# A change to a kernel

A Trainium2 kernel in raw Bass. Each change is traced through the code before it is run; then its result is given, and at the end why.

## The inputs

From the reference program:

~~~python
D_MODEL = 1024
BATCH = 1
SEQ = 256
DEPTH = 1
GLA_HEADS = 4
GLA_DK = 128
GLA_DV = 128
GLA_RANK = 16
GLA_TAU = 16.0
GLA_CHUNK = 16
DIL_PATTERNS = ((128, 1), (512, 4), (2048, 16))
DIL_GROUPS = 3
DIL_HEADS = 4
DIL_DH = 128
DIL_BLOCK = 128
N_GROUPS = 4
EXPERTS_PER_GROUP = 8
N_EXPERTS = N_GROUPS * EXPERTS_PER_GROUP
TOP_K = 2
D_EXPERT = 512
MOE_BLOCK = 128
EPS = 1e-6
GLA_QK_W = GLA_HEADS * GLA_DK
GLA_V_W = GLA_HEADS * GLA_DV
DIL_W = DIL_HEADS * DIL_DH
SPLIT_SIZES = (GLA_QK_W, GLA_QK_W, GLA_V_W, GLA_V_W, GLA_RANK) + (DIL_W,) * (3 * DIL_GROUPS)
IN_COLS = sum(SPLIT_SIZES)
SPLIT_POINTS = tuple(int(v) for v in np.cumsum(SPLIT_SIZES)[:-1])
ALIBI_SLOPES = tuple(2.0 ** (-8.0 * (i + 1) / (DIL_GROUPS * DIL_HEADS)) for i in range(DIL_GROUPS * DIL_HEADS))
DEPTH_2 = 2
HEAD_DIM = 64
A_HEADS = D_MODEL // 256
B_HEADS = D_MODEL // 256
C_HEADS = D_MODEL // 128
A_WIDTH = A_HEADS * HEAD_DIM
B_WIDTH = B_HEADS * HEAD_DIM
C_WIDTH = C_HEADS * HEAD_DIM
def setup_inputs(seed=0):
    out = dict(first_inputs(seed))
    for name, value in second_inputs(seed + 1).items():
        if name != "x":
            out[name + "_2"] = value
    return out
def setup_inputs(seed=0):
    import zlib
    import numpy as np
    out = dict(_drawn_inputs(seed))
    spreads = {}
    factors = {'dil_k_norm_g': 4.219,
     'b_branch_gate': 4.479,
     'b_router_group': 8.0,
     'rw_k_k_2': 4.023,
     'router_b_2': 2.765}
    for name, (base, spread) in spreads.items():
        noise = np.random.default_rng([zlib.crc32(name.encode()), seed]).standard_normal(out[name].shape)
        drawn = base * np.exp(spread * noise) if base else spread * noise
        out[name] = jnp.asarray(drawn.astype(out[name].dtype))
    for name, factor in factors.items():
        out[name] = (out[name] * factor).astype(out[name].dtype)
    return out
~~~

## The kernel

This version passes the check below. Parts that the changes do not touch are left out, as marked.

~~~python
import collections
import itertools
from contextlib import ExitStack
import numpy as np
import concourse.bass as bass
from concourse import mybir
F32 = mybir.dt.float32
I32 = mybir.dt.int32
F32R = mybir.dt.float32r
ALU = mybir.AluOpType
ACT = mybir.ActivationFunctionType
AX = mybir.AxisListType.X
P = 128
S = 256
NT = S // P
D = 1024
KC = D // P
# ... lines 18 to 48 left out
RAW, HIGH = 9, 5
# ... lines 50 to 54 left out
BAR = DFF // 2
# ... lines 56 to 59 left out
TOGETHER = 4
assert RAW * PIECE == SLOTS * SLOT
class Arena:
    def __init__(self, flat):
        self.flat, self.at = flat, 0
    def take(self, *shape):
        n = int(np.prod(shape))
        view = self.flat[:, self.at:self.at + n]
        self.at += n
        assert self.at <= self.flat.shape[1], (self.at, self.flat.shape)
        if len(shape) == 2:
            return view.rearrange("p (a b) -> p a b", a=shape[0])
        if len(shape) == 3:
            return view.rearrange("p (a b c) -> p a b c", a=shape[0], b=shape[1])
        if len(shape) == 4:
            return view.rearrange("p (a b c d) -> p a b c d", a=shape[0], b=shape[1], c=shape[2])
        return view
class Group:
    def __init__(self, size):
        self.size, self.pieces, self.done, self.high = size, [], {"act": 0, "dve": 0}, None
class Piece:
    pass
class Job:
    def __init__(self, tile, col, n, off, engine, evac, q):
        self.tile, self.col, self.n, self.off, self.engine, self.evac, self.q = tile, col, n, off, engine, evac, q
def emit(nc, d, out):
    ctx = ExitStack()
    with ctx:
        ctx.enter_context(nc.allow_non_contiguous_dma(reason="small per-feature parameters"))
        def sb(name, shape, dt=F32):
            return ctx.enter_context(nc.sbuf_tensor(name, shape, dt))
        def sem(name):
            return ctx.enter_context(nc.semaphore(name))
        ps = ctx.enter_context(nc.psum_tensor("ps", [P, 8, 512], F32))
        def sb_split(name, shape):
            t = sb(name, shape)
            at = nc.sbuf_base - 4 * int(np.prod(shape[1:]))
            return t, nc.alloc_sbuf_tensor_at(f"{name}_parts", shape, F32R, offset=at)
        ring, ring_parts = sb_split("ring", [P, SLOTS, SLOT])
        ring_flat, ring_parts_flat = [r[:].rearrange("p s n -> p (s n)") for r in (ring, ring_parts)]
        x = sb("x", [P, NT, D])
        hT, hT_parts = sb_split("hT", [P, KC, S])
        ident = sb("ident", [P, P])
        tri_inc = sb("tri_inc", [P, P])
        tri_str = sb("tri_str", [P, P])
        tri_aft = sb("tri_aft", [P, P])
        causal_up = sb("causal_up", [P, P])
        low_b = sb("low_b", [P, 6, RC])
        up_b = sb("up_b", [P, RC])
        tri_inc_c = sb("tri_inc_c", [P, RC])
        tri_str_c = sb("tri_str_c", [P, RC])
        eye_c = sb("eye_c", [P, RC])
        sum_parts = sb("sum_parts", [P, 32])
        causal_neg = sb("causal_neg", [P, S])
        block16 = sb("block16", [P, NCH])
        half_ind = sb("half_ind", [P, 2])
        cmp_ok = sb("cmp_ok", [P, NT, 16])
        cmp_neg = sb("cmp_neg", [P, NT, 16])
        desc = sb("desc", [P, 32])
        ones = sb("ones", [P, P])
        small = sb("small", [P, 128])
        gate_w = sb("gate_w", [P, NT, 48])
        r_pairs = sb("r_pairs", [P, 2 * NT + 1, PAIRS])
        rstd = sb("rstd", [P, NT])
        g1T = sb("g1T", [P, KC])
        g2T = sb("g2T", [P, KC])
        gla_bT = sb("gla_bT", [P, GH])
        dil_gT = sb("dil_gT", [P, 2, DG])
        r1_w = sb("r1_w", [P, KC, 36])
        r1_b = sb("r1_b", [P, 36])
        l_gT = sb("l_gT", [P, 3 * LAYERS, KC])
        l_bsT = sb("l_bsT", [P, AH])
        l_posT = sb("l_posT", [P, 16])
        r2_w = sb("r2_w", [P, KC, NE2])
        r2_b = sb("r2_b", [P, NE2])
        pos_i = sb("pos_i", [P, NT], I32)
        most = sb("most", [P, 2], I32)
        slot_no = sb("slot_no", [P, P])
        freq = sb("freq", [P, ROPE_HALF])
        cos_t = sb("cos_t", [P, NT, ROPE_HALF])
# ... lines 140 to 145 stand in the diff
        high_parts = nc.alloc_sbuf_tensor_at("high_parts", [P, HI_END - HI_BASE], F32R, offset=nc.sbuf_base - 4 * (n_arena - HI_BASE))
        MT = Arena(arena)
        MT.at = n_arena - 2048
        gla_mask = MT.take(P)
        negdist = MT.take(S)
        dil_mask = MT.take(DG, S)
        scan_keep = MT.take(S)
        gla_og = MT.take(GD)
        eps_c, block16_h, block16_q = gla_og[:, 1:2], gla_og[:, 4:8], gla_og[:, 8:10]
        gla_a2 = MT.take(GW)[0:RANK]
        MT.at = TOP = n_arena - 4544
        l_mu = MT.take(1024)
        l_row = MT.take(9, 256)
        l_lora = MT.take(2, 256)
        l_ws = MT.take(AH, P)
        l_w2 = MT.take(3, HD)
        stage_done = sem("stage_done")
        piece_ready = [sem(f"piece{s}_ready") for s in range(RAW + MORE + 2)]
        upper, split, used = sem("upper"), sem("split"), sem("used")
        proj_done = sem("proj_done")
        evac_act = sem("evac_act")
        evac_dve = sem("evac_dve")
        dve_step = sem("dve_step")
        act_step = sem("act_step")
        sems = {}
        step_place = {}
        ROOT_TURNS = 4
        NORM_STEPS = 7 + 1 + 4 * ROOT_TURNS + 1
        def count_steps(name, order):
            total = sum(order.values())
            at = 0
            for step, n in order.items():
                step_place[step] = (name, at, total)
                at += n
        count_steps("decay_tensor", {"g_rstd_row": 1, "g_logit": 1})
        count_steps("decay_scalar", {"g_abs": 1, "g_ln": 1, "g_exp": 1})
        count_steps("decay_vector", {"masks_made": 1, "g_diag": 1, "g_lrT": 1, "g_cum": 2, "c_summed": 4, "moe1_gates": 1, "ffn_added": 4, "expert_order": 1, "moe2_gates": 1, "row_numbers": 2})
        for what, engine in (("turned", "tensor"), ("scores", "tensor"), ("hi", "scalar"), ("lo", "vector")):
            count_steps(f"{what}_{engine}", {f"g_{what}": GH, f"d_{what}": DH})
        count_steps("ple_tensor", {"moe1_half_done": 1, "ple_turned": 1, "wide_gated": NE2 * DFF // BAR, "ple1_turned": 1, "moe2_half_done": 1})
        count_steps("ple_scalar", {"moe1_half_upper": 1, "ple_rowsT": 2, "moe2_half_upper": 1})
        count_steps("ple_vector", {"moe1_half_y": 1, "ple_lo": 1, "ple0_added": 4, "moe2_half_y": 1, "ple1_added": 4})
        count_steps("rw_tensor", {"rw_loT_psum": 1, "rw_lin": 1, "rw_cum": 1, "rw_turned": 4, "rw_scores": 2,
                                  "rw_y_psum1a": 1, "rw_y_psum1b": 1, "rw_dt1": 2, "rw_mv_psum": 1,
                                  "rw_t_psum2a": 1, "rw_y_psum2a": 1, "rw_t_psum2b": 1, "rw_y_psum2b": 1, "rw_dt2": 2,
                                  "rw_t_psum3a": 1, "rw_y_psum3a": 1, "rw_t_psum3b": 1, "rw_y_psum3b": 1, "rw_dt3": 2,
                                  "rw_t_psum4a": 1, "rw_y_psum4a": 1, "rw_t_psum4b": 1, "rw_y_psum4b": 1, "rw_dt4": 2,
                                  "rw_t_psum5a": 1, "rw_y_psum5a": 1, "rw_t_psum5b": 1, "rw_y_psum5b": 1, "rw_dt5": 2,
                                  "rw_Uv_psum": 1, "rw_WT_psum": 1,
                                  "rw_dH1": 1, "rw_WH1": 1, "rw_dH2": 1, "rw_WH2": 1, "rw_dH3": 1, "rw_WH3": 1, "rw_RH": 1,
                                  "rw_Y": 1})
        count_steps("rw_scalar", {"rw_lora": 1, "rw_sig": 2, "rw_g": 1, "rw_total": 1, "rw_cend": 1, "rw_exp": 1, "rw_kkrt": 1,
                                  "rw_AT": 1, "rw_L": 1, "rw_y1a": 1, "rw_y1b": 1, "rw_mv": 1,
                                  "rw_t2a": 1, "rw_y2a": 1, "rw_t2b": 1, "rw_y2b": 1, "rw_t3a": 1, "rw_y3a": 1, "rw_t3b": 1, "rw_y3b": 1,
                                  "rw_t4a": 1, "rw_y4a": 1, "rw_t4b": 1, "rw_y4b": 1, "rw_t5a": 1, "rw_y5a": 1, "rw_t5b": 1, "rw_y5b": 1,
                                  "rw_WT": 1})
        count_steps("rw_vector", {"rw_loT": 1, "rw_logit": 1, "rw_lw": 1, "rw_kk2": 1, "rw_rkab": 2, "rw_BT": 1,
                                  "rw_tt1": 1, "rw_t1": 1, "rw_masked": 1, "rw_tt2": 2, "rw_tt3": 2, "rw_tt4": 2,
                                  "rw_tt5": 2, "rw_tt6": 2, "rw_Uv": 1, "rw_H1": 1, "rw_U1": 1,
                                  "rw_H2": 1, "rw_U2": 1, "rw_H3": 1, "rw_U3": 1, "rw_cent": 1, "rw_seed": 1})
        count_steps("rw_pool", {"rw_lm": 5, "rw_norm": NORM_STEPS, "rw_yn": 1})
        count_steps("nsa_tensor", {"nsa_blkT": 1, "nsa_k": 1, "nsa_qr": 1, "nsa_q": 1, "nsa_hidT": 1, "nsa_cmp": 1,
                                   "nsa_sc": 1, "nsa_pcturned": 1, "nsa_abT": 2})
        count_steps("nsa_scalar", {"nsa_pairs": 1, "nsa_rest": 1, "nsa_k2": 1, "nsa_kT": 1, "nsa_qrT": 1, "nsa_gate": 1,
                                   "nsa_qT": 1, "nsa_gexp": 1, "nsa_cexp": 1, "nsa_out": 4})
        count_steps("nsa_vector", {"nsa_krot": 1, "nsa_rot": 1, "nsa_blk": 1, "nsa_row": 1, "nsa_gpoly": 1, "nsa_hid": 1,
                                   "nsa_kc": 1, "nsa_cmax": 1, "nsa_pc": 1, "nsa_pcT": 1, "nsa_ablo": 2, "nsa_olo": 2})
        def sig(name):
            name = step_place[name][0] if name in step_place else name
            if name not in sems:
                sems[name] = sem(name)
            return sems[name]
        def ended(name, k=1, layer=0, per_layer=0):
            if name in step_place:
                _, before, total = step_place[name]
                return sig(name), layer * total + before + k
            return sig(name), layer * per_layer + k
        order = {"piece": 0, "split": 0, "job": 0, "act": 0, "dve": 0}
        piece_val = [0] * (RAW + MORE + 2)
        more_at = n_arena - MORE * PIECE
        slot_flat = [ring_flat[:, s * PIECE:(s + 1) * PIECE] for s in range(RAW)] + \
            [arena[:, more_at + k * PIECE:more_at + (k + 1) * PIECE] for k in (4, 2, 0, 1, 3)] + \
            [arena[:, PAIR_SLOT:PAIR_SLOT + PIECE], hT[:].rearrange("p c s -> p (c s)")]
        line, free_at = collections.deque(range(RAW)), {}
        def add_slots(slots, value):
            line.extendleft(reversed(slots))
            free_at.update((s, value) for s in slots)
        def drop_slots(n):
            for s in range(RAW, RAW + n):
                line.remove(s)
        jobs_of, pieces_of = {}, {}
        def new_piece(copies, group=None):
            p = Piece()
            p.n, p.slot, p.jobs = order["piece"], line.popleft(), []
            p.flat = slot_flat[p.slot]
            order["piece"] += 1
            line.append(p.slot)
# ... lines 243 to 246 left out
            for a, b, src, *part in copies:
                width, at = part or (src.shape[2], 0)
                rows = p.flat[:, a:b].rearrange("p (c n) -> p c n", n=width)
                p.copies.append((rows[:, :, at:at + src.shape[2]], src))
            p.size = max(c[1] for c in copies)
            if group:
                order["split"] += 1
                p.k, p.group, p.at = order["split"], group, len(group.pieces)
                group.pieces.append(p)
            return p
        last_on = {}
        def project(name, weight, kc, width, engines, group, first=0, striped=False, blocks=None, banks=(0, 1, 2, 3), k_first=False):
            pieces_of[name], jobs_of[name] = [], []
            rows = weight.rearrange("(p c) n -> p c n" if striped else "(c p) n -> p c n", c=kc)
            def jobs(p, col, n, off):
                for t in range(1 if n == RANK else NT):
# ... lines 263 to 268 left out
                    p.jobs.append(j)
                    jobs_of[name].append(j)
# ... lines 271 to 277 left out
                starts = [starts[2], starts[1], starts[0]] + starts[3:]
            parts = blocks or [[(c0, min(512, width - c0))] for c0 in starts]
            if kc == PLE // P:
                p = new_piece([(0, PIECE, rows)], group)
                p.c0, p.chunks, p.width, p.last = 0, kc, width, True
                for ((c0, n),) in parts:
                    jobs(p, c0, n, c0)
                done(p)
                pieces_of[name].append(p)
                return
            if k_first:
                for c in range(0, kc, kc // 2):
                    for k, ((c0, n),) in enumerate(parts):
                        p = new_piece([(0, kc // 2 * n, rows[:, c:c + kc // 2, c0:c0 + n])], group)
                        p.c0, p.chunks, p.width, p.last = c, kc // 2, n, c > 0
                        pieces_of[name].append(p)
                        if c == 0:
                            jobs(p, c0, n, 0)
                        else:
                            p.jobs = pieces_of[name][k].jobs
                            done(p)
                return
            for k, part in enumerate(parts):
                n = sum(m for _, m in part)
                places = [sum(m for _, m in part[:i]) for i in range(len(part))]
                chunks = kc if kc * n <= PIECE else kc // 2
                for c in range(0, kc, chunks):
                    p = new_piece([(0, chunks * n, rows[:, c:c + chunks, c0:c0 + m], n, at) for (c0, m), at in zip(part, places)], group)
                    p.c0, p.chunks, p.width, p.last = c, chunks, n, c + chunks == kc
                    pieces_of[name].append(p)
                    if c == 0:
                        jobs(p, k if blocks else part[0][0], n, 0)
                    else:
                        p.jobs = pieces_of[name][-2].jobs
                    if p.last:
                        done(p)
        class Ffn:
            pass
        def weights_of(w1, w3, w2, striped=True):
            f = Ffn()
            f.w1, f.w3 = [w.rearrange("e (p c) n -> e p c n" if striped else "e (c p) n -> e p c n", c=KC) for w in (w1, w3)]
            f.w2 = w2.rearrange("e (b p c) n -> e b p (c n)", p=P, c=FB // P)
            return f
        def down_pieces_of(f, w2, e, c0, n):
            rows = w2[e][c0:c0 + n].rearrange("(p c) n -> p c n", p=P)
            return [new_piece([(0, PIECE, rows[:, c:c + 2, :])], f.group) for c in range(0, n // P, 2)]
        def gu_pieces_of(f, e, c0, n):
            cols = slice(c0, c0 + n)
            if n == 512:
                return [new_piece([(0, PIECE, w[e][:, 4 * h:4 * h + 4, cols])], f.group) for w in (f.w1, f.w3) for h in range(2)]
            half = PIECE // 2
            return [new_piece([(k * half, (k + 1) * half, w[e][:, 4 * h:4 * h + 4, cols]) for k, w in enumerate((f.w1, f.w3))],
                              f.group) for h in range(2)]
        def plan_dense(w1, w3, w2, nb):
            f = weights_of(w1, w3, w2, striped=False)
            f.steps, f.group, f.up, f.down = nb, Group(6), [], []
            for k in range(nb):
                f.up.append(gu_pieces_of(f, 0, k * FB, FB))
                f.down += down_pieces_of(f, w2, 0, k * FB, FB)
            return f
        class Step:
            pass
        moe_before = {"step": 0, "bucket": 0, "group": 0}
        def plan_wide(name, w1, w3, w2):
            f = weights_of(w1, w3, w2, striped=False)
            f.name, f.number = name, 2
            f.subs, f.e, f.cap, f.passes, f.buckets = NE2, 1, SPAN, 2, NE2
            f.base, f.plan = dict(moe_before), []
            f.rows_before = KC
            for b in range(f.buckets):
                for k in range(DFF // BAR):
                    st = Step()
                    st.bucket, st.c0, st.since = b, k * BAR, k
                    st.first, st.last = k == 0, (k + 1) * BAR == DFF
                    st.lots = LOTS_AT[b]
                    f.plan.append(st)
            bar = lambda flat, at: flat[:, at:at + BAR]
            n_ring = RAW * PIECE // BAR
            bars = [bar(ring_flat, k * BAR) for k in range(n_ring)] + [bar(hT[:].rearrange("p c s -> p (c s)"), 0)] + \
                [bar(arena, WIDE_SLOTS + k * BAR) for k in range(6)] + [bar(arena, wide_rows_at + k * BAR) for k in range(2)]
# ... lines 358 to 375 stand in the diff
                p.bars, p.slot = slots[p.place], signal[p.place]
                piece_val[p.slot] += 32
                p.ready = piece_val[p.slot]
                return p
            def up(st, c):
                cols = slice(st.c0, st.c0 + BAR)
                return piece(st, lambda e: [w[e].rearrange("a p c n -> (a p) c n")[:, c, cols] for w in (f.w1, f.w3)])
            def down(st, q):
                rows = lambda e: w2[e].rearrange("a n d -> (a n) d")[st.c0:st.c0 + BAR].rearrange("(p c) n -> p (c n)", p=P)
                return piece(st, lambda e: [rows(e)[:, (2 * q + h) * BAR:(2 * q + h + 1) * BAR] for h in range(2)])
            f.seen = set()
            for s, st in enumerate(f.plan):
                st.own, st.no = s + 1, f.base["step"] + s + 1
                if st.bucket == TOGETHER - 2 and st.first:
                    f.line.remove(rows_slot)
                if st.bucket == f.buckets - 1 and st.first:
                    for slot in found_slots:
                        f.line.remove(slot)
                st.up = [up(st, c) for c in range(KC)]
                if s:
                    f.plan[s - 1].down = [down(f.plan[s - 1], q) for q in range(D * BAR // P // (2 * BAR))]
            st.down = [down(st, q) for q in range(D * BAR // P // (2 * BAR))]
            for w, u in enumerate(under):
                for r in u:
                    free_at[r] = max(free_at[r], f.free[w])
            moe_before["step"] += len(f.plan)
            moe_before["bucket"] += f.buckets
            moe_before["group"] += f.buckets // TOGETHER
            f.until = order["piece"]
            f.found_adds = 4 * f.base["bucket"] + 2 * NT
            f.adds = f.found_adds + 4
            plan_rest(f, DFF)
            return f
        def plan_rest(f, width):
            f.nb = width // FB
            f.steps = f.e * f.nb
            f.slots = [k % SLOTS for k in range(f.steps)]
            f.fills = [f.slots.count(s) for s in range(SLOTS)]
            f.nth = [f.slots[:k + 1].count(s) for k, s in enumerate(f.slots)]
        def plan_pairs(name, w1, w3, w2):
            f = weights_of(w1, w3, w2)
            f.name, f.number = name, 1
            f.subs, f.e, f.cap, f.passes = PAIRS, 2, HALF, 2
            f.buckets = PAIRS // 2
            f.base, f.plan = dict(moe_before), []
            rows = [w2[e].rearrange("(p c) n -> p c n", p=P) for e in range(NE1)]
            for b in range(f.buckets):
                for j in range(2):
                    st = Step()
                    st.bucket, st.j, st.experts = b, j, (4 * b + j, 4 * b + 2 + j)
                    f.plan.append(st)
            def down(st):
                return [[new_piece([(0, PIECE, rows[e][:, c:c + 2, :])]) for e in st.experts] for c in (0, 2)]
            def pair(st, w, c):
                first = order["piece"] - f.first
                if first in (4, 10):
                    if first == 10:
                        add_slots([RAW + MORE + 1], None)
                    add_slots(range(RAW, RAW + 2) if first == 4 else range(RAW + 2, RAW + MORE + 1),
                              pieces_of["y_att" if first == 4 else "out_1"][-1].n + 1)
                return [new_piece([(0, PIECE, w[e][:, c:c + 4, :])]) for e in st.experts]
            f.first = order["piece"]
            for s, st in enumerate(f.plan):
                st.no = s + 1
                st.up = [pair(st, w, c) for w in (f.w1, f.w3) for c in (0, 4)]
                if s:
                    f.plan[s - 1].down = down(f.plan[s - 1])
            st.down = down(st)
            drop_slots(MORE + 2)
            moe_before["step"] += len(f.plan)
            moe_before["bucket"] += f.buckets
            moe_before["group"] += f.buckets // TOGETHER
            f.until = order["piece"]
            f.adds = 4 * moe_before["bucket"]
            plan_rest(f, DE1)
            return f
        group_m = Group(3)
        in_blocks = [[(4 * GW, RANK)]] + [[(k * GW + h * GD, GD) for k in range(4)] for h in range(GH)]
        dil_cols = [(ZA + (3 * g + k) * GW + h * DD, DD) for h in range(DH)
                    for k, g in [(k, g) for g in range(DG) for k in range(2)] + [(2, g) for g in range(DG)]]
# ... lines 456 to 464 left out
        for l in range(LAYERS):
            for groups, size in ((group_in, 3), (group_out, 4), (group_ple, 5)):
                groups.append(Group(size))
            project(f"in_{l}", d["w_in_2"][l], KC, ZW, ["act"], group_in[l], first=ZB0)
            cmp_pieces.append([new_piece([(0, PIECE, d[w][l].rearrange("(i p) h -> p i h", p=P))])
# ... lines 470 to 521 left out
        def stream_bucket(sp, f, m, g):
            n = m.nth(f, g)
            def wait_free(step, k):
                users = [q for q in range(f.steps) if f.slots[q] == f.slots[k]]
# ... lines 526 to 530 left out
            def down(k):
                wait_free("used", k)
                load_down(sp, f, f.slots[k], g * f.e + k // f.nb, k % f.nb, m(f"down{f.slots[k]}_ready"))
            for k, slot in enumerate(f.slots):
# ... lines 535 to 539 left out
        def stream_moe(sp, f):
            if f is moe1:
                lot = [p for st in f.plan for pair in st.up + st.down for p in pair]
                stream(sp, sorted(lot, key=lambda p: p.n))
            else:
                lot = [p for st in f.plan for p in st.up] + [p for st in f.plan for p in st.down]
                stream_ranked(sp, sorted(lot, key=lambda p: p.n))
# ... lines 547 to 707 left out
        def evacuate(eng, name, engine, copy=None, norm=None, hook=None, x_done=None, behind=None):
# ... lines 709 to 744 left out
        nt_sq = arena[:, NT * D:NT * D + D]
        nt_squares = arena[:, 4448:4448 + D].rearrange("p (t n) -> p t n", t=NT)
        late_squares = arena[:, HI_AT:HI_AT + NT * D].rearrange("p (t n) -> p t n", t=NT)
# ... lines 748 to 873 left out
        for l in range(LAYERS):
            for k, g in enumerate(("g_mix_2", "g_ffn_2", "g_ple_2")):
                P1_LOADS.append((l_gT[:, 3 * l + k, :], d[g][l].rearrange("(c p) -> p c", c=KC)))
        def layer_loads(l):
            lot = [(l_mu[:], d["rw_mu_2"][l:l + 1].to_broadcast([P, 1024]))]
            for k, n in enumerate(("rw_w0_2", "rw_a0_2", "rw_k_k_2", "rw_k_a_2", "rw_r_k_2", "rw_gn_g_2", "rw_gn_b_2",
# ... lines 880 to 883 left out
                lot.append((l_row[:, k, :], src.to_broadcast([P, 256])))
# ... lines 885 to 907 left out
        MI = Arena(arena)
# ... lines 909 to 1022 left out
        B1 = Arena(arena)
# ... lines 1024 to 1045 left out
        MA = Arena(arena)
# ... lines 1047 to 1067 left out
        MB = Arena(arena)
# ... lines 1069 to 1357 left out
        def heads_of(k):
            return arena[:, b1_at:b1_at + GH * 7 * S].rearrange("p (h n) -> p h n", h=GH)[:, :, k * S:(k + 1) * S]
        first_masks = []
        def first_masks_dve(dve):
            first_masks.append(masks_dve(dve))
# ... lines 1363 to 1586 left out
        MR = Arena(arena)
# ... lines 1588 to 1635 left out
        def ranked_place_dve(dve):
            upto, total = router_psum(moe2)
            place = r_place[:, :, 0:NE2]
            dve.wait_ge(sig("router_psum"), 2 * moe2.number)
            dve.tensor_copy(place[:, 1], total[:, 0, :])
            dve.tensor_tensor(place[:, 0], upto[:, 0, :], r_hit[:, 0, 0:NE2], ALU.mult)
            vstep(dve, dve.scalar_tensor_tensor(out=o_key[:], in0=total[:, 0, :], scalar=float(NE2), in1=o_key_base[:], op0=ALU.mult, op1=ALU.add))
            dve.tensor_tensor(place[:, 1], place[:, 1], upto[:, 1, :], ALU.add)
            vstep(dve, dve.scalar_tensor_tensor(out=o_key[:], in0=total[:, 1, :], scalar=float(NE2), in1=o_key[:], op0=ALU.mult, op1=ALU.add))
            dve.tensor_tensor(place[:, 1], place[:, 1], r_hit[:, 1, 0:NE2], ALU.mult)
# ... lines 1646 to 1650 left out
            ranked(dve, o_place, place)
# ... lines 1652 to 1821 left out
        m_sg = arena[:, MX.at:MX.at + 512]
        MX.at += 512
        m_hid = arena[:, MX.at:MX.at + 512]
# ... lines 1825 to 1830 left out
        m_gate = arena[:, MX.at:MX.at + 36]
        m_rstd = arena[:, MX.at + 36:MX.at + 37]
# ... lines 1833 to 1841 left out
        MX = Arena(arena)
# ... lines 1843 to 1848 left out
        wide_y = arena[:, HI_AT:HI_AT + D]
# ... lines 1850 to 1852 left out
        MX.at = WIDE_SLOTS + 6 * BAR
        assert FOUND >= WIDE_SLOTS + 2 * BAR and FOUND + 2 * NT * D <= MX.at
# ... lines 1855 to 1857 left out
        LANE = BAR // 4
# ... lines 1859 to 1870 left out
        MO = Arena(arena)
# ... lines 1872 to 1877 left out
        wide_gate, wide_slots = arena[:, MR_AT:MR_AT + 48], arena[:, MR_AT + 48:MR_AT + 56]
        MX.at = MR_AT + MR_SIZE + 1024
        pair_hidT = MX.take(4, P)
        MF = Arena(arena)
# ... lines 1882 to 1912 left out
        def ring_gu(f, k, tensor=ring):
            return tensor[:, f.slots[k], 0:GU].rearrange("p (c n) -> p c n", c=KC)
        def ring_down(f, k, tensor=ring):
            return tensor[:, f.slots[k], GU:SLOT].rearrange("p (c n) -> p c n", c=FB // P)
# ... lines 1917 to 2105 left out
        def act_upper_gu(act, f, m, g, k, pieces):
            if pieces[0] == 0:
                act.wait_ge(*m.at(f"slot{f.slots[k]}_ready", 32 * (m.nth(f, g) * f.fills[f.slots[k]] + f.nth[k])))
# ... lines 2109 to 2119 left out
        def moe_act_bucket(act, f, m, g, last):
# ... lines 2121 to 2123 left out
            for k in range(f.steps):
# ... lines 2125 to 2134 left out
                act.wait_ge(*m.at(f"down{f.slots[k]}_ready", 16 * (m.nth(f, g) * f.fills[f.slots[k]] + f.nth[k])))
# ... lines 2136 to 2141 left out
        def moe_dve_sel(dve, f, m, g):
            for t in range(NT):
                place = r_place[:, t, g:g + 1] if isinstance(g, int) else r_place[:, t, bass.ds(g, 1)]
                ins = dve.tensor_scalar(e_sel[:, t, :], slot_no[:], place, None, ALU.is_equal)
# ... lines 2146 to 2492 left out
        def wide_pe(pe, f):
# ... lines 2494 to 2568 left out
            def down(st, j):
# ... lines 2570 to 2578 left out
                for p in st.down[at // (2 * BAR):]:
                    q = p.n - st.down[0].n
                    if at <= 2 * BAR * q < at + D or j == 0 and q == 0:
                        pe.wait_ge(piece_ready[p.slot], p.ready)
                runs = []
                for s in range(4):
                    c, end = at + 256 * s, at + 256 * s + 256
                    parts = []
                    while c < end:
                        n = min(end, (c // BAR + 1) * BAR) - c
                        parts.append((c - at - 256 * s, n, st.down[c // (2 * BAR)].bars[c // BAR % 2][:, c % BAR:c % BAR + n]))
                        c += n
                    runs.append(parts)
# ... lines 2592 to 2598 left out
                if any(at < 2 * BAR * (q + 1) <= at + D for q in range(len(st.down))):
# ... lines 2600 to 2713 left out
        def wide_dve(dve, f):
# ... lines 2715 to 2748 left out
            def row_numbers():
                place = r_place[:, :, 0:NE2]
# ... lines 2751 to 2754 left out
                vstep(dve, dve.tensor_tensor(wide_at, place, per_tile(o_key[:]), ALU.add))
                vstep(dve, dve.scalar_tensor_tensor(out=o_key[:], in0=o_rank[:], scalar=float(RANK_AT[-1]), in1=o_cap[:],
                                                    op0=ALU.not_equal, op1=ALU.mult))
                vstep(dve, dve.tensor_tensor(o_kept, place, per_tile(o_key[:]), ALU.is_le))
# ... lines 2759 to 2872 left out
        ML = Arena(arena)
# ... lines 2874 to 2909 left out
        MW = Arena(arena)
# ... lines 2911 to 3433 left out
        MN = Arena(arena)
# ... lines 3435 to 3455 left out
        n_k2 = n_kc2 = arena[:, 5680:6704].rearrange("p (t k g s n) -> p t k g s n", t=NT, k=2, g=CG, s=2)
# ... lines 3457 to 3826 left out
        p_gate = arena[:, 0:NT * D].rearrange("p (t n) -> p t n", t=NT)
        p_t = arena[:, 3 * D:3 * D + NT * D].rearrange("p (t n) -> p t n", t=NT)
        ROWS_AT = (0, n_arena - NT * PLE)
        p_rows = [arena[:, a:a + NT * PLE].rearrange("p (t n) -> p t n", t=NT) for a in ROWS_AT]
# ... lines 3831 to 3833 left out
        o_gain = arena[:, 8544:8544 + D]
        o_y = arena[:, 20 * D:22 * D].rearrange("p (t n) -> p t n", t=NT)
# ... lines 3836 to 4101 left out
        def _(sp):
# ... lines 4103 to 4114 left out
            for l in range(LAYERS):
# ... lines 4116 to 4131 left out
                if l == 0:
# ... lines 4133 to 4135 left out
                    stream(sp, sorted([p for up in ffn.up for p in up] + ffn.down, key=lambda p: p.n))
# ... lines 4137 to 4179 left out
~~~

## The check

Each version is built for the chip and then run in the instruction-level simulator with its race detector on. The run must end, and the outputs must be finite and agree with the reference within bounds. A version can fail by a data race, a semaphore race, a deadlock, NaN or inf, wrong values, a read of memory that it has not written, or a refusal by the build. The simulator fills memory that was never written with NaN and refuses most reads of bytes that still belong to an earlier tile.

## Change 1, to the kernel above

~~~diff
--- before.py
+++ after.py
@@ -140,6 +140,7 @@
         sin_t = sb("sin_t", [P, NT, ROPE_HALF])
         n_arena = (nc.sbuf_bytes_remaining - 512) // 4 // 8 * 8
         arena, arena_parts = sb_split("arena", [P, n_arena])
+        ONCE_SLOT = 4448
         WIDE_SLOTS, PAIR_SLOT, FOUND, TABLES = 16776, 14728, 20104, 26248
         wide_rows_at = 13704
         HI_BASE, HI_AT, HI_END = 7728, 10632, 10632 + 2 * (TOGETHER - 1) * KC * P + HIGH * PIECE
@@ -358,18 +359,23 @@
             slots = [bars[k:k + 2] for k in range(0, len(bars), 2)]
             under = [sorted({(k * BAR + i) // PIECE for k in (2 * w, 2 * w + 1) if k < n_ring for i in (0, BAR - 1)}) for w in range(len(slots))]
             hT_slot, rows_slot, found_slots = n_ring // 2, len(slots) - 1, (n_ring // 2 + 2, n_ring // 2 + 3)
+            once_slot = len(slots)
+            slots.append([bar(arena, ONCE_SLOT + k * BAR) for k in range(2)])
+            under.append([])
             turned, out_done = pieces_of["out_1_2"][1].n + 1, pieces_of["out_1_2"][-1].n + 1
-            signal = (0, 1, 3, 5, 6, 7, 8, 9, 10, 11, 12)
+            signal = (0, 1, 3, 5, 6, 7, 8, 9, 10, 11, 12, 13)
             assert len(signal) == len(slots) and all(g in u for g, u in zip(signal, under) if u)
             f.free = {w: max(free_at[r] for r in u) if u else out_done for w, u in enumerate(under)}
             for w in found_slots + (rows_slot,):
                 f.free[w] = turned
-            f.line = collections.deque(sorted(range(len(slots)), key=lambda w: (w == hT_slot, f.free[w], w)))
+            f.line = sorted(range(once_slot), key=lambda w: (w == hT_slot, f.free[w], w))
+            f.line = collections.deque(f.line[0:KC - 1] + [once_slot] + f.line[KC - 1:])
             def piece(st, source):
                 p = Piece()
                 p.n, p.place, p.bucket, p.source = order["piece"], f.line.popleft(), st.bucket, source
                 order["piece"] += 1
-                f.line.append(p.place)
+                if p.place != once_slot:
+                    f.line.append(p.place)
                 p.free_at, f.free[p.place] = f.free[p.place], p.n + 1
                 p.late = p.place == hT_slot and hT_slot not in f.seen
                 f.seen.add(p.place)
~~~

### Trace

1. The diff, hunk by hunk.
 - Hunk 1 adds `ONCE_SLOT = 4448`, a column of the SBUF arena.
 - Hunk 2a appends a slot of two bars at `ONCE_SLOT + k * BAR`, with `under` empty.
 - Hunk 2b adds entry 13 to `signal`, the piece semaphore of the new slot.
 - Hunk 2c inserts the new slot into `f.line` after `KC - 1` entries.
 - Hunk 2d returns every slot to the line except the new one.

2. Sizes. `PIECE` is 2048, since `hT` serves as one slot and holds 8*256 columns. The old `signal` has 11 entries, so there are 22 bars: 13 ring + 1 hT + 6 + 2. Thus 18432 // BAR = 13. Taking `BAR = DFF // 2` as a multiple of 128 gives 1408. The new slot covers columns 4448 to 7264. It ends before `HI_BASE` 7728, and so before `wide_rows_at` 13704. No allocation grows: the bars are views of `arena`.

3. Does the assertion hold? `slots` becomes 12 long and `signal` 12 long. `under` is empty for the new entry, so the membership test skips it. `zip` aligns index 11 with 13. `hT_slot` = 6, `rows_slot` = 10 and `found_slots` = (8, 9) are computed before the append, so `len(slots) - 1` still names the rows pair. Closed.

4. Is semaphore 13 valid and unambiguous? `slot_flat` lists five extra arena slots, so `MORE` is 5 and `piece_ready` has 16 entries. Index 13 is a slot of `plan_pairs`. `piece_val[p.slot] += 32` continues from the total left by those pieces, and the two bars bring 16 each. The Trainium skill page on DMA says that only the full increment means the data landed, and `p.ready` includes all 32. The earlier pieces on 13 were weights of the first MoE, well before the second model's `out_1_2`, and the wide DMA is gated on that. `drop_slots(MORE + 2)` keeps later `new_piece` calls off 13. Closed on the printed lines.

5. Rotation by hand. The sorted line is L0 to L10, with the hT slot last. Step 0's up pieces 0..6 take L0..L6, and piece 7 takes the new slot. Step 1's up pieces 8..15 take L7..L10, then L0..L3. Piece 12 on L0 gets `free_at` = piece 0's number + 1, formerly piece 11 did. Down pieces of step 0 are 16..19 and take L4..L7. Until bucket 2, each reuse still depends on a piece 11 or 12 places earlier, and PE's demand sequence is unchanged. The new slot is never appended again, so it is filled exactly once.

6. Could removal raise, or leave a late occupant? At bucket 2, 44 pieces are planned; 43 use the recurring slots. Every recurring slot is appended at once after `popleft`, so `f.line.remove(rows_slot)` finds it, and likewise both found slots at the last bucket. The last occupant of a removed slot moves by about one piece. The code that writes rows there is left out, so its wait cannot be checked against that shift.

7. Does the hT slot get loaded too early? Its first piece moves from number 10 to 11, and `p.late = p.place == hT_slot and hT_slot not in f.seen` still marks it. Numbers are carried per piece in `p.place`, `p.slot` and `p.ready`; the printed `down` wait uses these. Closed.

8. Who else uses 4448..7264 around the load? `f.free` for the empty `under` is `out_done`, one past the last piece of `out_1_2`. `n_k2` at 5680..6704 belongs to attention, before that output projection. `p_t` spans 3072..5120, used by the per-layer embedding, which precedes layer 1's mixer or follows the MoE; piece 7 is read in step 0, so its last read comes long before the later use. `nt_squares` at 4448..5472 is the close one: a norm after the projection using it would meet the DMA. `late_squares` at 10632 is a separate area that could serve that norm; the lines choosing between them are left out.

9. Do the MoE's own buffers cover the slot? `wide_y` is at 10632, `FOUND` at 20104, `o_gain` at 8544. The positions of the `MR` and `MO` arenas are left out. Filling the slot only once fits an area with later tenants, but their waits are unseen.

10. Weighing. Counts, assertions, rotation and semaphore values all close. The riskiest access is the DMA into 4448..7264 beside the norm's squares; its gate is `else out_done`, and no printed line shows a conflicting access after it. If it fails, a data race there comes first. The forecast is a pass, with that doubt remaining.

Verdict before the run: it passes the check (chance of passing: 62 in 100).

### Result

The version failed with a data race.

~~~text
RaceCondition: Single-core race (core 0)
WRITE(arena) without proper synchronization with prior op WRITE(arena) which is Activation instruction #653, but this WRITE is only synchronized with Activation instructions through #648. The current op is SDMA packets on HWDGE queue of SP (qSPDynamicHW) engines 0,1,2,3,4,5,6,7,8,9,10,11,12,13,14,15 (#497 on engine 0).
Prior Instruction I-20656 : ACT Activation out=[dt.float32@arena_set+4448:[[27744, 128], [1, 512]], dt.float32@small_set+108:[[128, 128], [1, 1]]] in=[dt.float32@x_set:[[2048, 128], [1, 512]], 0, 1, 0] func=ActivationFunctionType.Square 
Current Instruction I-1050 :  SP DMACopy wait:S[used]>=309 out=[dt.float32@arena_set+4448:[[27744, 128], [1, 1408]]] in=[dt.float32@in_moe_w1_2_set+2523136:[[2816, 128], [1, 1408]]] queue=qSPDynamicHW mode=Copy oob_is_err=True cce_op=AluOpType.bypass single_packet=False ant_dge_precooked=True  update:S[piece13_ready]+=16
~~~

## Trying a fix

Step 8 named this area: Activation #653 writes `nt_squares` at 4448, while `used>=309` only reaches #648. The message's source offset 2523136 is 7 * 128 * 2816, chunk 7, thus the piece in `once_slot`. Its gate must follow the norm; use of the first wide piece likely does.

~~~diff
--- before.py
+++ after.py
@@ -369,4 +369,5 @@
             for w in found_slots + (rows_slot,):
                 f.free[w] = turned
+            f.free[once_slot] = order["piece"] + 1
             f.line = sorted(range(once_slot), key=lambda w: (w == hT_slot, f.free[w], w))
             f.line = collections.deque(f.line[0:KC - 1] + [once_slot] + f.line[KC - 1:])
~~~

Piece 7 now waits until the tensor engine has used the first wide piece. Its rows follow routing, which needs the statistics of both tiles, so the squares should be finished. The new risk is a deadlock: the left-out loop in `wide_pe` may need all eight up pieces before it signals the first, or SP may owe something later in its stream. Building one up piece per chunk suggests chunk-by-chunk use. Other tenants of the columns remain unseen. Chance of passing: 60 in 100.

The patched version passed the check.

The pass confirms that a gate after the norm removes the race; the patched version was not run on a chip. The patch cures the fault but adds more order than needed, since a wait for the end of the squares would order the two writes that the message names; whether other left-out accesses need more was not tried. It gives up the early load of piece 7, which now waits for the first wide piece to be used. The printed lists are sorted by piece number, so if the left-out `stream_ranked` issues them in that order, the pieces after piece 7 wait behind it as well. That this use follows the squares, and that piece 7 is not needed for it, were guesses at left-out lines.

## Why change 1 failed

The rule that decides the case is that the later writer of a range must wait for the earlier one, on every other engine that writes it. The message states it, and the Trainium skill page on the architecture calls unsynced concurrent access to the same memory a real hazard. Before the change no slot of the wide line covered these columns. On a chip, squares that land after the DMA would replace weights that the matmuls read; not run.

The trace in hindsight. Step 8 went wrong. It found the place, "`nt_squares` at 4448..5472 is the close one", and then passed over it on the chance that `late_squares` "could serve that norm", which no printed line shows. Step 10 then rests on "no printed line shows a conflicting access after it". That is literally so, since the uses of `nt_squares` are left out, but it is no evidence of safety. Step 10 was right that this access was the riskiest and that a failure would be a data race there.

The trace did see what the gate leaves open, "a norm after the projection using it would meet the DMA", and step 10 kept it as a doubt, but still forecast a pass. `out_done` is `pieces_of["out_1_2"][-1].n + 1`, a count of weight pieces consumed. It says nothing by itself about ACT work that follows the projection. The printed code gives a hint: the hT slot, besides its place in the line, carries `p.late = p.place == hT_slot and hT_slot not in f.seen`, a separate mark for its first load. The patched version keeps the columns and moves only the gate, so the gate was enough to mend.

The counts in steps 2 to 7 recount correctly: 13 ring bars, 12 slots, piece 7 in the new slot, 44 pieces before bucket 2. They bear on the slot's rotation, not on who last wrote its columns.

To carry over. When a prefetch slot is laid over an arena range, list every named view over those columns and check that the load's gate covers each view's last access before the load, by every engine, and that the accesses after it wait for the last read of the slot's columns that they touch. A count of consumed weight pieces does not by itself cover the activation work that follows the projection.
